# A change to a kernel

A Trainium2 kernel in Tile for eight cores. Each change is traced through the code before it is run; then its result is given, and at the end why.

## The inputs

From the reference program:

~~~python
D_MODEL = 1024
BATCH = 1
SEQ = 512
DEPTH = 2
HEAD_DIM = 64
ROPE_THETA = 10000.0
NORM_EPS = 1e-6
NEG_INF = -1e30
Q_BLOCK = 128
A_HEADS = 8
A_TOPK_MAX = 256
IDX_HEADS = 8
IDX_DIM = HEAD_DIM
B_HEADS = 4
B_VDIM = 2 * HEAD_DIM
SUBLN_EPS = 1e-5
C_HEADS = D_MODEL // HEAD_DIM
C_PATTERNS = ((128, 1), (512, 4), (2048, 16))
D_FF = ((8 * D_MODEL // 3 + 127) // 128) * 128
PLE_DIM = 256
N_EVEN = (DEPTH + 1) // 2
N_ODD = DEPTH // 2
EVEN_SPLITS = (
    A_HEADS * HEAD_DIM,
    HEAD_DIM,
    HEAD_DIM,
    IDX_HEADS * IDX_DIM,
    IDX_DIM,
    IDX_HEADS,
    2 * B_HEADS * HEAD_DIM,
    2 * B_HEADS * HEAD_DIM,
    B_HEADS * B_VDIM,
)
EVEN_IN = sum(EVEN_SPLITS)
EVEN_MIX_WIDTH = A_HEADS * HEAD_DIM + B_HEADS * B_VDIM
kernel_name = "hybrid_dsa_diff_dilated_macaron"
f32 = jnp.float32
_drawn_inputs = setup_float32
def setup_float32(seed: int = 0) -> dict:
    key = jax.random.key(0)
    ks = iter(jax.random.split(key, 32))
    def w(shape, fan_in):
        return jax.random.normal(next(ks), shape, f32) * (fan_in ** -0.5)
    def gain(shape):
        return 1.0 + 0.02 * jax.random.normal(next(ks), shape, f32)
    return {
        "x": jax.random.normal(next(ks), (BATCH, SEQ, D_MODEL), f32),
        "p": jax.random.normal(next(ks), (DEPTH, BATCH, SEQ, PLE_DIM), f32),
        "norm_ffn_a": gain((DEPTH, D_MODEL)),
        "ffn_a_wg": w((DEPTH, D_MODEL, D_FF), D_MODEL),
        "ffn_a_wu": w((DEPTH, D_MODEL, D_FF), D_MODEL),
        "ffn_a_wd": w((DEPTH, D_FF, D_MODEL), D_FF),
        "norm_mix": gain((DEPTH, D_MODEL)),
        "norm_ffn_b": gain((DEPTH, D_MODEL)),
        "ffn_b_wg": w((DEPTH, D_MODEL, D_FF), D_MODEL),
        "ffn_b_wu": w((DEPTH, D_MODEL, D_FF), D_MODEL),
        "ffn_b_wd": w((DEPTH, D_FF, D_MODEL), D_FF),
        "norm_ple": gain((DEPTH, D_MODEL)),
        "ple_gate": w((DEPTH, D_MODEL, D_MODEL), D_MODEL),
        "ple_proj": w((DEPTH, PLE_DIM, D_MODEL), PLE_DIM),
        "even_w_in": w((N_EVEN, D_MODEL, EVEN_IN), D_MODEL),
        "even_w_out": w((N_EVEN, EVEN_MIX_WIDTH, D_MODEL), EVEN_MIX_WIDTH),
        "diff_lambda_q1": 0.1 * jax.random.normal(next(ks), (N_EVEN, HEAD_DIM), f32),
        "diff_lambda_k1": 0.1 * jax.random.normal(next(ks), (N_EVEN, HEAD_DIM), f32),
        "diff_lambda_q2": 0.1 * jax.random.normal(next(ks), (N_EVEN, HEAD_DIM), f32),
        "diff_lambda_k2": 0.1 * jax.random.normal(next(ks), (N_EVEN, HEAD_DIM), f32),
        "diff_subln": gain((N_EVEN, B_VDIM)),
        "odd_w_in": w((N_ODD, D_MODEL, 3 * C_HEADS * HEAD_DIM), D_MODEL),
        "odd_w_out": w((N_ODD, C_HEADS * HEAD_DIM, D_MODEL), C_HEADS * HEAD_DIM),
        "final_norm": gain((D_MODEL,)),
    }
def setup_float32(seed=0):
    import zlib
    import numpy as np
    out = dict(_drawn_inputs(seed))
    spreads = {}
    factors = {'norm_ffn_a': 4.137,
     'norm_mix': 2.679,
     'norm_ffn_b': 6.581,
     'norm_ple': 64.0,
     'diff_subln': 19.969,
     'final_norm': 8.476}
    for name, (base, spread) in spreads.items():
        noise = np.random.default_rng([zlib.crc32(name.encode()), seed]).standard_normal(out[name].shape)
        drawn = base * np.exp(spread * noise) if base else spread * noise
        out[name] = __import__('jax').numpy.asarray(drawn.astype(out[name].dtype))
    for name, factor in factors.items():
        out[name] = (out[name] * factor).astype(out[name].dtype)
    return out
def setup_inputs():
    return {k: jnp.asarray(v).astype(jnp.bfloat16) for k, v in setup_float32(0).items()}
~~~

## The kernel

This version passes the check below. Parts that the changes do not touch are left out, as marked.

~~~python
import contextlib
import numpy as np
import ml_dtypes
from concourse import mybir
import concourse.bass as bass
F32 = mybir.dt.float32
F16 = mybir.dt.float16
BF16 = mybir.dt.bfloat16
ACT = mybir.ActivationFunctionType
ALU = mybir.AluOpType
AX = mybir.AxisListType
CORES = ("core_a", "core_b", "hbm")
T, D, NS, TC, G, C = 512, 1024, 2, 32, 4, 256
SK = 256
FF = 352
MW = [128, 128, 96]
NEG = -1e30
G8 = [list(range(8))]
LAMBDA_INIT = 0.8 - 0.6 * 1.0
LOADS = (
    ("fa0", 11.0, None),
    ("in0.0", 6.9, None),
# ... lines 23 to 37 left out
    def __init__(self, gen, clock, prio):
        self.gen, self.clock, self.prio = gen, clock, prio
        self.weight = self.need = self.cost = self.val = self.ret = None
        self.blocked = self.done = False
        self.waiters = []
def drive(roots, res, loads, fill):
# ... lines 44 to 53 left out
    def start(t):
        return t.clock if t.cost is None else max(t.clock, free.get(t.cost[0], 0.0))
    def rank(t):
        bulk = t.cost is not None and t.cost[2] == 0.0
        return start(t), bulk, bulk and t is not last, t.prio, t.clock
    while tasks:
# ... lines 60 to 69 left out
        if t.need is not None:
            k, n, waited = t.need
            res[k] -= n
            t.clock = max(t.clock, freed[k]) if waited else t.clock
            t.need = None
        elif t.cost is not None:
# ... lines 76 to 97 left out
        elif k == "join":
# ... lines 99 to 101 left out
            else:
                n.waiters.append(t)
                t.blocked = True
        elif k == "get":
# ... lines 106 to 115 left out
        elif k == "used":
            used.setdefault(req[1], []).append(t.clock)
        else:
            t.cost = req
def input_shard_spec():
    return {
        "ffn_a_wg": (None, None, CORES),
        "ffn_a_wu": (None, None, CORES),
        "ffn_a_wd": (None, CORES, None),
        "ffn_b_wg": (None, None, CORES),
        "ffn_b_wu": (None, None, CORES),
        "ffn_b_wd": (None, CORES, None),
    }
def _tables():
    bf = ml_dtypes.bfloat16
    inv = 1.0 / (10000.0 ** (np.arange(0, 64, 2, dtype=np.float32) / np.float32(64)))
    ang = np.arange(T, dtype=np.float32)[:, None] * inv[None, :].astype(np.float32)
    c, s = np.cos(ang), np.sin(ang)
    cc = np.concatenate([c, c], 1).reshape(NS, 8, TC, 64)
    ss = np.concatenate([-s, s], 1).reshape(NS, 8, TC, 64)
    rope = np.zeros((8, 4, TC, NS, 2, 64), np.float32)
    for cg in range(4):
        f = 0.125 if cg % 2 == 0 else 1.0
        rope[:, cg, :, :, 0] = cc.transpose(1, 2, 0, 3) * f
        rope[:, cg, :, :, 1] = ss.transpose(1, 2, 0, 3) * f
    i = np.arange(T)[:, None]
    j = np.arange(T)[None, :]
    causal = j <= i
    cnt = (causal & (i - j <= 128)).astype(np.float64) + (causal & (i % 4 == j % 4)) + (causal & (i % 16 == j % 16))
    m0 = np.where(causal, 0.0, NEG)
    m1 = np.where(cnt > 0, np.log(np.maximum(cnt, 1.0)), NEG)
    mk = np.zeros((8, 128, 5 * SK), bf)
    def put(col, m, s, keys):
        blk = m[s * SK : (s + 1) * SK][:, keys].reshape(SK, -1, 8, 2, TC // 2).transpose(0, 1, 3, 2, 4).reshape(8, TC, -1)
        hi = blk.astype(bf)
        lo = np.where(blk > NEG / 2, blk - hi.astype(np.float64), 0.0).astype(bf)
        mk[:, 0:TC, col : col + blk.shape[2]] = hi
        mk[:, TC : 2 * TC, col : col + blk.shape[2]] = lo
    put(0, m0, 0, slice(0, SK))
    put(SK, m0, 1, slice(SK, 2 * SK))
    put(2 * SK, m1, 0, slice(0, SK))
    put(3 * SK, m1, 1, slice(0, 2 * SK))
    r = np.arange(128)
    ii = (r[:, None] % 32 == r[None, :] % 32).astype(np.float32)
    mkl = ii.copy()
    mkl[64:] = 0.0
    sel = np.zeros((128, 2, 128), np.float32)
    for ch in range(2):
        sel[ch * 32 : ch * 32 + 32, ch] = ii[:32]
    cb = np.concatenate([mkl, sel.reshape(128, 256), np.eye(128)], 1).astype(bf)
    dp = np.zeros((2, 2, 32, 2, 32), np.float32)
    for a in range(2):
        for e in range(2):
            dp[a, e, :, a, :] = np.eye(32)
    c16 = dp.reshape(128, 64).astype(np.float16)
    c32 = np.concatenate([ii, np.eye(128)], 1).astype(np.float32)
    return rope.reshape(8 * 128, NS * 128), mk.reshape(8 * 128, 5 * SK), cb, c16, c32
def kernel(tc, ins, outs):
    nc = tc.nc
    pe, act, dve, pool_e, sp = nc.tensor, nc.scalar, nc.vector, nc.gpsimd, nc.sync
    rope_np, mk_np, cb_np, c16_np, c32_np = _tables()
    d_rope = nc.inline_tensor(rope_np, name="t_rope")
# ... lines 178 to 181 left out
    SYNC_DEP = mybir.DependencyInfo(mybir.DependencyClass.Sync, mybir.DependencyReason.DATA)
    with contextlib.ExitStack() as es:
        cst = es.enter_context(tc.sbuf_pool(name="cst", bufs=1))
        wts = es.enter_context(tc.sbuf_pool(name="wts", bufs=1))
        ap_ = es.enter_context(tc.sbuf_pool(name="actp", bufs=1))
        att = es.enter_context(tc.sbuf_pool(name="att", bufs=1))
        sm = es.enter_context(tc.sbuf_pool(name="sm", bufs=4))
        psp = es.enter_context(tc.psum_pool(name="psp", bufs=7))
        psw = es.enter_context(tc.psum_pool(name="psw", bufs=1))
        drm = es.enter_context(tc.tile_pool(name="drm", bufs=1, space=bass.MemoryType.DRAM))
        def ps(dt=F32, name="ps"):
            return psp.tile([128, 512 if dt == F32 else 1024], dt, name=name, tag="b")
        mark = [cst.tile([1, 1], F32, name=f"mark{s}") for s in range(NS)]
        for s in range(NS):
            m = pool_e.memset(mark[s][:], 0.0)
            tc.hold_ready_signals(G8, m.ins, stream=f"s{s}")
        h = [cst.tile([128, C], F32, name=f"h{s}") for s in range(NS)]
        xin = [cst.tile([128, C], BF16, name=f"xin{s}") for s in range(NS)]
        prow = cst.tile([TC, 2, NS, 256], BF16, name="prow")
        warm = cst.tile([128, 1], F32, name="warm")
        dve.memset(warm[:], 0.0)
        apid = act.partition_id()
        for s in range(NS):
            act.dma_start(out=xin[s][:], in_=ins["x"][0, bass.ds(apid * TC + s * SK, TC), :].rearrange("t (q c) -> q t c", q=G))
        rope = cst.tile([128, NS, 2, 64], F32, name="rope")
        act.activation(warm[:], warm[:], ACT.Exp)
        c32 = cst.tile([128, 512], F32, name="c32")
        sp.dma_start(out=c32[:, 0:256], in_=d_c32[:, :])
        gall = cst.tile([64, 128], BF16, name="gall")
        GN = ("norm_ffn_a", "norm_mix", "norm_ffn_b", "norm_ple")
        def load_gain(i):
            sp.dma_start(out=gall[i * 16 : i * 16 + 16, :], in_=ins[GN[i]][:, :].rearrange("l (k p) -> (l k) p", p=128))
# ... lines 214 to 217 left out
        c16 = cst.tile([128, 320], F16, name="c16")
        II32, ID32, II32m, ON32 = c32[:, 0:128], c32[:, 128:256], c32[:, 256:384], c32[:, 384:512]
# ... lines 220 to 223 left out
        dve.tensor_scalar(HALF16, ID32, 0.5, None, op0=ALU.mult)
        mhalf = cst.tile([128, 1], F32, name="mhalf")
# ... lines 226 to 228 left out
        def wdma(out, in_):
            d = sp.dma_start(out=out, in_=in_)
            n = min(depth[0], cap[0])
            if len(flight) >= n:
                tc.add_manual_dep(d.ins, flight[-n].ins.name, SYNC_DEP, reason="bounded loads in flight")
            flight.append(d)
        def load_ffn(which, layer):
            wg = wts.tile([128, 8, FF], BF16, name="wg", tag="wg", bufs=2)
            wu = wts.tile([128, 8, FF], BF16, name="wu", tag="wu", bufs=2)
            wd = wts.tile([128, 3, D], BF16, name="wd", tag="wd", bufs=2)
            sg = ins[f"ffn_{which}_wg"][layer].rearrange("(k p) f -> p k f", p=128)
            su = ins[f"ffn_{which}_wu"][layer].rearrange("(k p) f -> p k f", p=128)
            for k in range(0, 8, 4):
                wdma(wg[:, k : k + 4, :], sg[:, k : k + 4, :])
                wdma(wu[:, k : k + 4, :], su[:, k : k + 4, :])
                if len(flight) == 2:
                    pid = sp.partition_id()
                    sp.dma_start(out=rope[:].rearrange("p a b c -> p (a b c)"), in_=d_rope[bass.ds(pid * 128, 128), :])
                    rank.append(pid)
            sd = ins[f"ffn_{which}_wd"][layer]
            depth[0] = 2 if len(flight) == 4 else 3
            for k in range(2):
                wdma(wd[:, k, :], sd[k * 128 : k * 128 + 128, :])
            depth[0] = 3
            wdma(wd[0:96, 2, :], sd[256:352, :])
            return wg, wu, wd
        def load_mat(src, k, n, tag="w16", by_row=False):
            sr = src.rearrange("(k p) f -> p k f", p=128)
            cuts = [(c, min(1024, n - c)) for c in range(0, n, 1024)]
            chunks = [wts.tile([128, k, m], BF16, name=tag, tag=tag, bufs=4 if tag == "w16" else 1) for _, m in cuts]
            order = [(x, i) for i in range(k) for x in range(len(cuts))] if by_row else [(x, i) for x in range(len(cuts)) for i in range(k)]
            for x, i in order:
                c, m = cuts[x]
                wdma(chunks[x][:, i, :], sr[:, i, c : c + m])
            return chunks
        W = {}
        W["fa0"] = load_ffn("a", 0)
        pid = rank[0]
        depth[0] = 4
        W["in0"] = load_mat(ins["even_w_in"][0], 8, 2760, by_row=True)
        depth[0] = 3
        wdma(DP16, d_c16[:, :])
        mk = cst.tile([128, 5 * SK], BF16, name="mk")
        wdma(mk[:], d_mk[bass.ds(pid * 128, 128), :])
        cb = cst.tile([128, 512], BF16, name="cb")
        wdma(cb[:], d_cb[:, :])
        MKL, SELb, IDb = cb[:, 0:128], cb[:, 128:384].rearrange("p (c n) -> p c n", c=2), cb[:, 384:512]
        gfin = cst.tile([128, C], BF16, name="gfin")
        lqk = cst.tile([128, 4, 64], BF16, name="lqk")
        for i, n in enumerate(("diff_lambda_q1", "diff_lambda_k1", "diff_lambda_q2", "diff_lambda_k2")):
            wdma(lqk[:, i, :], ins[n][0].partition_broadcast(128))
        subl = cst.tile([128, 1], BF16, name="subl")
        wdma(subl[:], ins["diff_subln"][0].rearrange("(d o) -> d o", o=1))
        W["out0"] = load_mat(ins["even_w_out"][0], 8, 1024)
        W["fb0"] = load_ffn("b", 0)
        for L in range(2):
            for s in range(NS):
                wdma(prow[:, L, s, :], ins["p"][L, 0, bass.ds(pid * TC + s * SK, TC), :])
        W["pp0"] = load_mat(ins["ple_proj"][0], 2, 1024, "pp")
        cap[0] = 2
# ... lines 289 to 300 left out
        g16 = cst.tile([64, 128], F32, name="g16")
        gTa = cst.tile([128, 8, 2, G], F32, name="gTa")
        def gains():
            yield "D", 0.15, 0.1
            dve.tensor_copy(g16[:], gall[:])
            yield GET
            yield "P", 0.15, 0.15
            ptg = ps(name="ptg")
            pe.transpose(ptg[:, 0:64], g16[:], ID32[0:64, 0:64])
            yield "D", 0.25, 0.1
            dve.tensor_copy(gTa[:], ptg[:, 0:64].rearrange("p (i q j) -> p i j q", q=G, j=2))
            dve.tensor_scalar(gTa[:, 6:8], gTa[:, 6:8], 0.5, None, op0=ALU.mult)
            yield PUT
        gT = {(n, l): gTa[:, i * 2 + l] for i, n in enumerate(GN) for l in range(2)}
        selb = []
        for s in range(NS):
            t_ = att.tile([128, (s + 1) * 128], BF16, name=f"selb{s}")
            pool_e.memset(t_[:], 0.0)
            selb.append(t_)
        coef = cst.tile([128, 1], F32, name="coef")
        dpc = cst.tile([128, 64], F16, name="dpc")
        dve.memset(coef[:], 1.0)
        subs = cst.tile([128, 1], F32, name="subs")
        GET = ("get", "psum", 1)
        PUT = ("put", "psum", 1)
        ORDER_DEP = mybir.DependencyInfo(mybir.DependencyClass.NoSync, mybir.DependencyReason.DATA)
        turn = []
        def in_turn(*insts):
            for i in insts:
                if turn:
                    tc.add_manual_dep(i.ins, turn[-1].ins.name, ORDER_DEP, reason="issue order on Pool")
                turn.append(i)
        def open_behind(s, ap):
            m = pool_e.tensor_copy(mark[s][:], ap)
            in_turn(m)
            tc.hold_ready_signals(G8, m.ins, stream=f"s{s}")
        pend = [None] * NS
        def landed(s, po):
            def upd():
                yield "D", 0.35, 0.1
                dve.tensor_copy(h[s][:], po)
            pend[s] = (po, (yield "fork", upd(), -0.5))
        vlast = [None] * NS
        Dn = [ap_.tile([128, 128], F16, name=f"Dn{s}") for s in range(NS)]
        def rstd(s, opens=False, over=None):
            yield "A", 0.4, 0.2
            junk = ap_.tile([128, C], BF16, name="junk", bufs=2)
            ss = sm.tile([128, 1], F32, name=f"ss{s}")
            act.activation(junk[:], h[s][:] if pend[s] is None else pend[s][0], ACT.Square, accum_out=ss[:])
            if pend[s] is not None:
                yield "join", pend[s][1]
# ... lines 352 to 356 left out
            if over is not None:
                yield "D", 0.08, 0.1
                rv = sm.tile([128, 1], F32, name=f"rv{s}", bufs=1)
                dve.reciprocal(rv[:], over[:])
            yield GET
            yield "P", 0.14, 0.15
            pm = ps(name="pm")
            pe.matmul(pm[:, 0:1], lhsT=II32m, rhs=ss[:], start=True, stop=True)
            yield "D", 0.1, 0.1
            v = sm.tile([128, 1], F32, name=f"v{s}")
# ... lines 367 to 373 left out
            r = sm.tile([128, 1], F32, name=f"r{s}")
            in_turn(pool_e.tensor_tensor(out=r[:], in0=v[:], in1=mhalf[:], op=ALU.pow))
            return r
        def norm_T(s, g, opens=True):
            h16 = ap_.tile([128, C], F16, name=f"h16_{s}")
            def half(after):
                if after is not None:
                    yield "join", after[1]
                yield "G", 0.45, 0.1
                in_turn(pool_e.tensor_copy(h16[:], h[s][:]))
# ... lines 384 to 389 left out
        def norm_own(s, g, opens=True):
            yield "A", 0.3, 0.1
            h16 = ap_.tile([128, C], F16, name=f"h16_{s}")
            act.copy(h16[:], pend[s][0])
            rt = yield "fork", rstd(s, opens, vlast[s])
            return (yield from turned(s, h16, g)), rt
        def turned(s, h16, g):
# ... lines 397 to 402 left out
            hT = ap_.tile([128, 2, 128], F16, name=f"hT{s}")
# ... lines 404 to 411 left out
        def kt_own(hT, k):
            q, j = k // 2, k % 2
            return hT[:, j, q * TC : (q + 1) * TC]
        def own_mm(po, hT, w, cols, nk=8):
            width = max(sum(n for _, n, _ in rngs) for rngs in cols)
            for k in range(nk):
                if k % 2 == 0:
                    yield "P", width / 512 * 0.53, 0.0, 32
                own_k(po, hT, w, cols, k, nk)
        def own_k(po, hT, w, cols, k, nk=8):
            if True:
                for cg, rngs in enumerate(cols):
                    for x, (o, n, off) in enumerate(rngs):
                        first = x == 0
                        while n > 0:
                            m = min(n, 1024 - o % 1024)
                            pe.matmul(po[cg * TC : (cg + 1) * TC, off : off + m], lhsT=kt_own(hT, k), rhs=w[o // 1024][:, k, o % 1024 : o % 1024 + m], start=(k == 0 and first), stop=(k == nk - 1), skip_group_check=(m < n or not first or len(rngs) > 1))
                            o, n, off, first = o + m, n - m, off + m, False
        def ffn(s, wname, g):
            wg, wu, wd = W[wname]
            hT = yield from norm_T(s, g, wname != "fa0")
            al = ap_.tile([128, 8, 2, 128], F16, name=f"al{s}", tag=f"ex{s}")
# ... lines 434 to 438 left out
            hf = ap_.tile([128, 3, SK], F16, name=f"hf{s}")
            def post(m, gu):
                yield "A", 0.3, 0.15
                n = MW[m]
                th = ap_.tile([128, 256], F32, name="th", bufs=2)
# ... lines 444 to 448 left out
                sl = ap_.tile([128, 256], F32, name="sl", bufs=2)
# ... lines 450 to 469 left out
            rso = ap_.tile([128, 8, C], F16, name=f"rso{s}")
            def evac(S2, pd, e):
                yield "AD"[e], 0.3, 0.1
                (act.copy, dve.tensor_copy)[e](rso[:, S2, :], pd)
                return None
            def down(pd, i, S, ms):
                for m in ms:
                    for q in range(G):
                        pe.matmul(pd[q * TC : (q + 1) * TC, i * C : (i + 1) * C], lhsT=hf[0 : MW[m], m, S * TC : (S + 1) * TC], rhs=wd[0 : MW[m], m, q * C : (q + 1) * C], start=(m == 0), stop=(m == 2))
            def last(e1, e2):
                yield "join", e1
                yield "join", e2
                yield PUT
# ... lines 483 to 491 left out
            for s2 in range(4):
# ... lines 493 to 498 left out
                for i in range(2):
                    S = s2 * 2 + i
# ... lines 501 to 507 left out
            rsi = ap_.tile([128, 8, C], F16, name=f"rsi{s}", tag=f"ex{s}")
# ... lines 509 to 521 left out
        def rope_tile(xv, n0, n1, nh, outs_, s, r):
            yield "D", 2.1 * nh / 8, 0.1
            a = ap_.tile([128, nh, 64], F32, name=f"ra{nh}", tag=f"ra{nh}")
            b = ap_.tile([128, nh, 64], F32, name=f"rb{nh}")
            P = n1 - n0
            dve.scalar_tensor_tensor(out=a[n0:n1], in0=xv, scalar=r[n0:n1], in1=rope[n0:n1, s, 0, :].unsqueeze(1).broadcast_to([P, nh, 64]), op0=ALU.mult, op1=ALU.mult)
            for x in range(2):
                d0, s0 = x * 32, (1 - x) * 32
                dve.scalar_tensor_tensor(out=b[n0:n1, :, d0 : d0 + 32], in0=xv[:, :, s0 : s0 + 32], scalar=r[n0:n1], in1=rope[n0:n1, s, 1, d0 : d0 + 32].unsqueeze(1).broadcast_to([P, nh, 32]), op0=ALU.mult, op1=ALU.mult)
            for o in outs_:
                dve.tensor_tensor(out=o, in0=a[n0:n1], in1=b[n0:n1], op=ALU.add)
        def rope_k(x, out, s):
            yield "G", 1.2, 0.1
            a = ap_.tile([128, 64], F32, name=f"ka{s}")
            b = ap_.tile([128, 64], F32, name=f"kb{s}")
            in_turn(pool_e.tensor_tensor(out=a[:], in0=x[:], in1=rope[:, s, 0, :], op=ALU.mult))
            for h0 in range(2):
                d0, s0 = h0 * 32, (1 - h0) * 32
                in_turn(pool_e.tensor_tensor(out=b[:, d0 : d0 + 32], in0=x[:, s0 : s0 + 32], in1=rope[:, s, 1, d0 : d0 + 32], op=ALU.mult))
            for d in range(2):
                in_turn(pool_e.tensor_tensor(out=out[:, d, :], in0=a[:], in1=b[:], op=ALU.add))
        def tr4(x16):
            yield GET
            yield "P", 0.3, 0.15
            pt = ps(F16, name="ptq")
            for hp in range(4):
                pe.transpose(pt[:, hp * 128 : hp * 128 + 128], x16[:, hp * 128 : hp * 128 + 128], ID16)
            return pt[:, 0:512].rearrange("p (a c t) -> p a c t", a=4, c=G)
        def scores(s, q_of, i, K, slot_of, mask=None):
            yield "P", (0.38 if mask else 0.16) + 0.13 * s * (2 if mask else 1), 0.15, 32
            S = ps(name="S")
# ... lines 553 to 563 left out
        def head(s, q_of, i, K, slot_of, mask, n, eng, pv):
# ... lines 565 to 568 left out
            S = yield from scores(s, q_of, i, K, slot_of, mask)
            yield "D", 0.33 * (s + 1), 0.1
            nm = sm.tile([128, 1], F32, name=f"nm{s}", bufs=4)
            dve.tensor_reduce(out=nm[:], in_=S[:, 0:nk], axis=AX.X, op=ALU.max, negate=True)
            yield "A", 0.2 + 0.2 * (s + 1), 0.15
            P = ap_.tile([128, nk], F16, name=f"P{s}", bufs=3)
            sum_ = sm.tile([128, 1], F32, name=f"sum{s}", bufs=4)
# ... lines 576 to 578 left out
            ri = sm.tile([128, 1], F32, name=f"ri{s}", bufs=4)
            dve.reciprocal(ri[:], sum_[:])
            yield "A", 0.26, 0.1
            Dm = ap_.tile([128, n], F16, name=f"D{n}", bufs=4)
            act.activation(Dm[:], ID16 if n == 128 else dpc[:], ACT.Copy, scale=ri[:])
            yield GET
            yield "P", 0.08 * nkt, 0.15
            pt = ps(name="ptp")
            for kt in range(nkt):
                pe.matmul(pt[:, kt * n : kt * n + n], lhsT=P[:, kt * 128 : kt * 128 + 128], rhs=Dm[:], start=True, stop=True)
            PT = ap_.tile([128, nkt * n], F16, name=f"PT{n}{s}", bufs=2)
            e = i % 2 if eng is None else eng
            yield "AD"[e], 0.2 + nkt * n / 512 * 0.4, 0.1
            (act.copy, dve.tensor_copy)[e](PT[:], pt[:, 0 : nkt * n])
            yield PUT
            yield "P", 0.08 * nkt, 0.1
            pv(i, PT)
            yield "put", f"h{s}", 1
        def out_proj(s, mT, w):
            yield GET
            yield "P", 0.53, 0.01
            po = ps(name="po")
            pe.matmul(po[:, 0:C], lhsT=ID32, rhs=h[s][:], start=True, stop=False, skip_group_check=True)
            yield "P", 1.05, 0.15, 32
            for k in range(8):
                for q in range(G):
                    pe.matmul(po[q * TC : (q + 1) * TC, 0:C], lhsT=mT[:, k, :], rhs=w[0][:, k, q * C : (q + 1) * C], start=False, stop=(k == 7), skip_group_check=True)
            yield from landed(s, po[:, 0:C])
        Kt = {0: [None, None], 1: [None, None]}
        Vt = {0: [None, None], 1: [None, None]}
        def transfer(busy, lat):
            yield "X", busy, lat
        def kv_gather(s, L, Ks, nslot, Vparts):
            K = att.tile([128, 8, nslot, TC], F16, name=f"K{L}{s}", tag=f"K{s}")
            Vs = [att.tile([128, 2, n], F16, name=f"V{L}{s}{i}", tag=f"V{s}{i}") for i, (_, n, _) in enumerate(Vparts)]
            with tc.collective(replica_groups=G8, shared_outs=[K[:]] + [v[:] for v in Vs], sems=1 + len(Vs), stream=f"s{s}") as cc:
                i0 = cc.remote_dma_broadcast_einops(K[:], Ks[:], remote_sem=cc.sems[0], repeat="R p s c -> S p R s c")
                iv = []
                for i, (src, n, g) in enumerate(Vparts):
                    m = n // g
                    incs = [cc.remote_dma_broadcast_einops(Vs[i][:, :, x * m : x * m + m], src(x), remote_sem=cc.sems[1 + i], repeat="R (k p) c -> S (R p) k c", sizes={"k": 2}) for x in range(g)]
                    iv.append(sum(incs))
                in_turn(*cc.triggers)
                cc.wait_inc(cc.sems[0], i0, acquire=[K[:]])
                for i, x in enumerate(iv):
                    cc.wait_inc(cc.sems[1 + i], x, acquire=[Vs[i][:]])
            Kt[L][s], Vt[L][s] = K, Vs
        def topk(s, Sc):
            yield "A", 0.35, 0.1
            nc_ = (s + 1) * SK // 2
            isc = ap_.tile([64, nc_], F32, name=f"isc{s}")
            act.copy(isc[:, 0:nc_], Sc[0:64, 0:nc_])
            yield PUT
            Lst = ap_.tile([64, 128], F32, name=f"Lst{s}")
            wk = ap_.tile([64, nc_], F32, name=f"wk{s}")
            for r in range(16):
                yield "D", 0.2 + 0.13 * s, 0.15
                cur = isc if r == 0 else wk
                dve.max(out=Lst[:, r * 8 : r * 8 + 8], in_=cur[:, 0:nc_])
                if r < 15:
                    yield "D", 0.2 + 0.13 * s, 0.15
                    dve.match_replace(out=wk[:, 0:nc_], in_to_replace=Lst[:, r * 8 : r * 8 + 8], in_values=cur[:, 0:nc_], imm_value=-3e38)
            yield GET
            yield "P", 0.1, 0.15
            ptl = ps(name="ptl")
            pe.transpose(ptl[:, 0:64], Lst[:], ID32[0:64, 0:64])
            yield "A", 0.25, 0.15
            LT = ap_.tile([128, 2, 2, 32], F32, name=f"LT{s}")
            act.copy(LT[:], ptl[:, 0:64].rearrange("p (c q) -> p c q", c=2).unsqueeze(2).broadcast_to([128, 2, 2, 32]))
            yield PUT
            yield GET
            yield "P", 0.2, 0.15
            pab = ps(name="pab")
            for c in range(2):
                pe.transpose(pab[0:64, c * 128 : c * 128 + 128], LT[:, c].rearrange("p a b -> p (a b)"), ID32)
            yield "A", 0.3, 0.15
            AB = ap_.tile([64, 2, 128], F32, name=f"AB{s}")
            act.copy(AB[:].rearrange("p a b -> p (a b)"), pab[0:64, 0:256])
            yield PUT
            yield "D", 1.2, 0.1
            mn = ap_.tile([64, 129], F32, name=f"mn{s}")
            dve.tensor_tensor(out=mn[:, 0:127], in0=AB[:, 0, 0:127], in1=AB[:, 1, 126::-1], op=ALU.min)
            dve.tensor_copy(mn[:, 127:129], AB[:, :, 127])
            thr = sm.tile([64, 1], F32, name=f"thr{s}", bufs=1)
            dve.tensor_reduce(out=thr[:], in_=mn[:], axis=AX.X, op=ALU.max)
            dve.tensor_scalar(thr[:], thr[:], -1e29, None, op0=ALU.max)
            dve.tensor_scalar(selb[s][0:64, :], isc[:, 0:nc_], thr[:], NEG, op0=ALU.is_lt, op1=ALU.mult)
        def mixer0(s):
            nk = (s + 1) * SK
            nkt = 2 * (s + 1)
            nc_ = nk // 2
            w = W["in0"]
            hT, rt = yield from norm_own(s, gT["norm_mix", 0])
            P1COLS = [[(0, 512, 0)], [(640, 512, 0)], [(1224, 512, 0)], [(1736, 512, 0)]]
            P2COLS = [[(2248, 128, 0), (576, 64, 128)], [(2376, 128, 0), (512, 64, 128)], [(2504, 128, 0), (1152, 64, 128)], [(2632, 128, 0), (1152, 64, 128)]]
            yield "get", "burst", 1
            yield "get", "psum", 3
            p1, p2, p4 = ps(name="p1"), ps(name="p2"), ps(name="p4")
            if s == 0:
                for k in range(8):
# ... lines 679 to 681 left out
                    own_k(p1, hT, w, P1COLS, k)
            else:
                yield "weight", "in0"
                yield from own_mm(p2, hT, w, P2COLS)
            def side():
                r = yield "join", rt
                kk16 = ap_.tile([128, 2, 64], F16, name=f"kk16{s}")
                yield "A", 0.25, 0.1
                xk = ap_.tile([128, 64], F32, name=f"xk{s}")
# ... lines 691 to 693 left out
                V16 = ap_.tile([128, 256], F16, name=f"V16{s}")
                act.activation(V16[:, 0:128], p2[:, 0:128], ACT.Copy, scale=r[:])
                act.activation(V16[0:32, 128:256].rearrange("p (a b) -> p a b", a=2), p2[0:32, 128:192].unsqueeze(1).broadcast_to([32, 2, 64]), ACT.Copy, scale=r[0:32])
                yield PUT
                yield "join", rk
                yield GET
                yield "P", 0.15, 0.15
                ptk = ps(F16, name="ptk")
                pe.transpose(ptk[:, 0:128], kk16[:].rearrange("p a b -> p (a b)"), ID16)
                yield "A", 0.2, 0.1
                Ks = ap_.tile([128, 6, TC], F16, name=f"Ks{s}")
                act.copy(Ks[:, 4:6, :], ptk[:, 0:128].rearrange("p (a b) -> p a b", a=4)[:, 1:4:2, :])
                yield PUT
                return Ks, V16
            sd = yield "fork", side()
            if s > 0:
                yield from own_mm(p1, hT, w, P1COLS)
            yield "P", 0.2, 0.1, 32
            for k in range(8):
                for g_ in range(4):
                    pe.matmul(p4[g_ * TC : (g_ + 1) * TC, 0:2], lhsT=kt_own(hT, k), rhs=w[1][:, k, 192 + g_ : 200 : 4], start=(k == 0), stop=(k == 7))
            yield "used", "in0"
            yield "put", "burst", 1
            x1 = ap_.tile([128, 512], F16, name=f"x16{s}")
# ... lines 718 to 722 left out
            yield "A", 0.3, 0.1
            act.copy(Ks[:, 0:4, :], t1[:, :, 3, :])
            kv_gather(s, 0, Ks, 6, [(lambda x: V16[x * TC : (x + 1) * TC, 0:128], 512, 4), (lambda x: V16[0:TC, 128:256], 128, 1)])
            kx = yield "fork", transfer(2.0, 1.0)
            yield "A", 0.45, 0.1
            qT = att.tile([128, 3, 4, TC], F16, name=f"qT{s}", tag=f"qT{s}")
            act.copy(qT[:], t1[:, :, 0:3, :].rearrange("p a c t -> p c a t"))
            yield PUT
            wi = sm.tile([128, 2], F32, name=f"wi{s}", bufs=1)
            dve.tensor_scalar(wi[:], p4[:, 0:2], r[:], None, op0=ALU.mult)
            yield PUT
            yield "join", kx
            K, V = Kt[0], Vt[0]
            wII = ap_.tile([128, 2, 32], F16, name=f"wII{s}")
            yield "D", 0.25, 0.1
            for i in range(2):
                dve.tensor_scalar(wII[:, i, :], II32[:, 0:32], wi[:, i : i + 1], None, op0=ALU.mult)
            rls = []
            for i in range(2):
                yield GET
                S = yield from scores(s, lambda hp: qT[:, 1, hp, :], i, K, lambda hp: 5)
                yield "A", 0.2 + 0.2 * (s + 1), 0.15
                rl = ap_.tile([128, nk], F16, name=f"rl{s}{i}")
                act.activation(rl[:], S[:, 0:nk], ACT.Relu)
                yield PUT
                rls.append(rl)
            yield GET
            yield "P", 0.35 * (s + 1), 0.15
            sc = ps(name="sc")
            for c in range(2):
                o = sc[c * 32 : c * 32 + 32, 0:nc_]
                masked = s == 0 or c == 1
                for i in range(2):
                    pe.matmul(o, lhsT=wII[:, i, :], rhs=rls[i][:, c * nc_ : (c + 1) * nc_], start=(i == 0), stop=(i == 1 and not masked))
                if masked:
                    mo = c * nc_ if s == 0 else SK
                    pe.matmul(o, lhsT=MKL[:, 0:32], rhs=mk[:, mo : mo + nc_], start=False, stop=True)
            tk = yield "fork", topk(s, sc), -0.5
            mT = att.tile([128, 8, TC], F16, name=f"mT{s}")
            def heads_b():
                yield GET
                OB = ps(name="OB")
                def pv(i, PT):
                    for hp2 in range(2):
                        hp = i * 2 + hp2
                        for kt in range(nkt):
                            pe.matmul(OB[:, hp * TC : (hp + 1) * TC], lhsT=V[kt // 2][0][:, kt % 2, hp * 128 : hp * 128 + 128], rhs=PT[:, kt * 64 + hp2 * TC : kt * 64 + (hp2 + 1) * TC], start=(kt == 0), stop=(kt == nkt - 1))
                def b_mask(s2):
                    return [(MKL, mk[:, s * SK : (s + 1) * SK], 0, SK)] if s2 == s else []
                hs = []
                for i in range(2):
                    hs.append((yield "fork", head(s, lambda hp: qT[:, 2, hp, :], i, K, lambda hp: hp, b_mask, 64, 0, pv)))
                for x in hs:
                    yield "join", x
                yield "A", 0.25, 0.15
                sq = ap_.tile([128, 128], F32, name=f"sq{s}")
                act.activation(sq[:], OB[:, 0:128], ACT.Square)
                yield GET
                yield "P", 0.2, 0.15
                pv_ = ps(name="pv")
                pe.matmul(pv_[:, 0:1], lhsT=sq[:], rhs=ON32[:, 0:1], start=True, stop=True)
                yield "D", 0.1, 0.1
                v2 = sm.tile([128, 1], F32, name=f"v2{s}", bufs=1)
# ... lines 786 to 788 left out
                r2 = sm.tile([128, 1], F32, name=f"r2{s}", bufs=1)
                in_turn(pool_e.tensor_tensor(out=r2[:], in0=v2[:], in1=mhalf[:], op=ALU.pow))
                yield "D", 0.2, 0.1
                dg = ap_.tile([128, 128], F32, name=f"dg{s}")
                dve.tensor_scalar(dg[:], ID32, r2[:], None, op0=ALU.mult)
                yield GET
                yield "P", 0.25, 0.15
                pv2 = ps(name="pv2")
                pe.matmul(pv2[:, 0:128], lhsT=ON32, rhs=dg[:], start=True, stop=True)
                yield "A", 0.25, 0.15
                vv_ = ap_.tile([128, 128], F32, name=f"vv2{s}")
                act.activation(vv_[:], pv2[:, 0:128], ACT.Copy, scale=128.0)
                yield PUT
                yield "D", 0.25, 0.1
                dve.scalar_tensor_tensor(out=mT[:, 4:8, :].rearrange("p a b -> p (a b)"), in0=OB[:, 0:128], scalar=subs[:], in1=vv_[:], op0=ALU.mult, op1=ALU.mult)
                yield PUT
            hb = yield "fork", heads_b()
            yield "join", tk
            yield GET
            OA = ps(name="OA")
            def a_mask(s2):
                if s == 0:
                    return [(SELb[:, 0, :], selb[s][:], 0, 128), (SELb[:, 1, :], selb[s][:], 128, 256)]
                return [(SELb[:, s2, :], selb[s][:], 0, SK)]
            def pva(i, PT):
                for kt in range(nkt):
                    pe.matmul(OA[:, i * 128 : i * 128 + 128], lhsT=V[kt // 2][1][:, kt % 2, :], rhs=PT[:, kt * 128 : kt * 128 + 128], start=(kt == 0), stop=(kt == nkt - 1))
            hs = []
            for i in range(2):
                hs.append((yield "fork", head(s, lambda hp: qT[:, 0, hp, :], i, K, lambda hp: 4, a_mask, 128, None, pva)))
            for x in hs:
                yield "join", x
            yield "A", 0.3, 0.1
            oav = OA[:, 0:256].rearrange("p (a b) -> p a b", a=4)
            for e in range(2):
                (dve.tensor_copy, act.copy)[e](mT[e * 64 : e * 64 + 64, 0:4, :], oav[e * 64 : e * 64 + 64, :, e * TC : (e + 1) * TC])
            yield PUT
            yield "join", hb
# ... lines 827 to 829 left out
        def mixer1(s):
# ... lines 831 to 835 left out
            yield "get", "psum", 2
            p1, p2 = ps(name="p1"), ps(name="p2")
            yield from own_mm(p1, hT, w, [[(0, 512, 0)], [(1024, 512, 0)], [(512, 512, 0)], [(1536, 512, 0)]])
            x1 = ap_.tile([128, 512], F16, name=f"x16{s}")
            V16 = ap_.tile([128, 256], F16, name=f"V16{s}")
            def vside():
                yield from own_mm(p2, hT, w, [[(2048 + g_ * 256, 256, 0)] for g_ in range(G)])
                yield "used", "in1"
                yield "put", "burst", 1
                r = yield "join", rt
                yield "A", 0.35, 0.1
                act.activation(V16[:], p2[:, 0:256], ACT.Copy, scale=r[:])
                yield PUT
# ... lines 849 to 854 left out
            Ks = ap_.tile([128, 8, TC], F16, name=f"Ksb{s}")
            for x in range(2):
                (act.copy, dve.tensor_copy)[x](Ks[:, x * 4 : x * 4 + 4, :], t1[:, :, 1 + 2 * x, :])
            yield "join", vs
            kv_gather(s, 1, Ks, 8, [(lambda x: V16[x * TC : (x + 1) * TC, :], 512, 2), (lambda x: V16[(x + 2) * TC : (x + 3) * TC, :], 512, 2)])
            kx = yield "fork", transfer(2.9, 0.4)
            yield "A", 0.3, 0.1
            qT = att.tile([128, 2, 4, TC], F16, name=f"qTb{s}", tag=f"qT{s}")
# ... lines 863 to 865 left out
            K, V = Kt[1], Vt[1]
            def mask(s2):
                o = 2 * SK if s == 0 else 3 * SK + s2 * SK
                return [(MKL, mk[:, o : o + SK], 0, SK)]
            mT = att.tile([128, 8, TC], F16, name=f"mT{s}")
            yield GET
            O = ps(name="O")
            qsel = lambda hp: qT[:, hp // 4, hp % 4, :]
            def pv(i, PT):
                for hp2 in range(2):
                    hp = i * 2 + hp2
                    for kt in range(nkt):
                        pe.matmul(O[:, hp * 64 : hp * 64 + 64], lhsT=V[kt // 2][hp // 4][:, kt % 2, (hp % 4) * 128 : (hp % 4) * 128 + 128], rhs=PT[:, kt * 128 + hp2 * 64 : kt * 128 + hp2 * 64 + 64], start=(kt == 0), stop=(kt == nkt - 1))
# ... lines 879 to 891 left out
        def ple_pre(s, L):
# ... lines 893 to 898 left out
            t_ = cst.tile([128, 2, TC], BF16, name=f"pT{s}{L}")
# ... lines 900 to 910 left out
        def ple(s, L):
# ... lines 912 to 919 left out
            th = ap_.tile([128, C], F32, name="th", bufs=2)
            act.activation(th[:], pg[:, 0:C], ACT.Tanh, scale=r[:])
            yield "D", 0.8, 0.1
            t2 = ap_.tile([128, C], F32, name="sl", bufs=2)
            dve.scalar_tensor_tensor(out=t2[:], in0=th[:], scalar=1.0, in1=pg[:, C : 2 * C], op0=ALU.add, op1=ALU.mult)
            dve.scalar_tensor_tensor(out=h[s][:], in0=t2[:], scalar=0.5, in1=h[s][:], op0=ALU.mult, op1=ALU.add)
            yield PUT
        def final(s):
            r = yield from rstd(s, True)
            yield "D", 0.4, 0.1
            y = ap_.tile([128, C], BF16, name=f"y{s}")
            dve.scalar_tensor_tensor(out=y[:], in0=h[s][:], scalar=r[:], in1=gfin[:], op0=ALU.mult, op1=ALU.mult)
            ya = att.tile([128, 8, C], BF16, name=f"ya{s}", tag=f"K{s}")
            with tc.collective(replica_groups=G8, shared_outs=[ya[:]], sems=1, stream=f"s{s}") as cc:
                inc = cc.remote_dma_broadcast_einops(ya[:], y[:], remote_sem=cc.sems[0], repeat="R p f -> S p R f")
                in_turn(*cc.triggers)
                cc.wait_inc(cc.sems[0], inc, acquire=[ya[:]])
            ov = outs[0][0, s * SK : (s + 1) * SK, :].rearrange("(r t) (q c) -> q t r c", r=8, q=G)
            for q in range(G):
                (sp, act)[q % 2 if s == NS - 1 else 0].dma_start(out=ov[q], in_=ya[q * TC : (q + 1) * TC])
        def stream(s):
            yield "prio", 0.0 + s * 0.5
            yield from ffn(s, "fa0", gT["norm_ffn_a", 0])
            yield "prio", 2.0 + s * 0.5
            yield from mixer0(s)
            yield "prio", 4.0 + s * 0.5
            yield from ffn(s, "fb0", gT["norm_ffn_b", 0])
            yield "prio", 6.0 + s * 0.5
            yield from ple(s, 0)
            yield "prio", 8.0 + s * 0.5
            yield from ffn(s, "fa1", gT["norm_ffn_a", 1])
            yield "prio", 10.0 + s * 0.5
            yield from mixer1(s)
            yield "prio", 12.0 + s * 0.5
            yield from ffn(s, "fb1", gT["norm_ffn_b", 1])
            yield "prio", 14.0 + s * 0.5
            yield from ple(s, 1)
            yield "prio", 16.0 + s * 0.5
            yield from final(s)
        def setup():
            lp = sm.tile([128, 2, 64], F32, name="lp", bufs=1)
            yield "D", 0.4, 0.1
            dve.tensor_tensor(out=lp[:], in0=lqk[:, 0:4:2, :], in1=lqk[:, 1:4:2, :], op=ALU.mult)
            ls = sm.tile([128, 2], F32, name="ls", bufs=1)
            dve.tensor_reduce(out=ls[:], in_=lp[:], axis=AX.X, op=ALU.add)
            le = sm.tile([128, 2], F32, name="le", bufs=1)
            yield "A", 0.1, 0.1
            act.activation(le[:], ls[:], ACT.Exp)
            yield "D", 0.6, 0.1
            nlam = sm.tile([128, 1], F32, name="nlam", bufs=1)
            dve.tensor_tensor(out=nlam[:], in0=le[:, 1:2], in1=le[:, 0:1], op=ALU.subtract)
            dve.tensor_scalar(nlam[:], nlam[:], -LAMBDA_INIT, None, op0=ALU.add)
            for a in range(2):
                dve.tensor_copy(coef[a * 64 + 32 : a * 64 + 64], nlam[a * 64 + 32 : a * 64 + 64])
            dve.tensor_scalar(dpc[:], DP16, coef[:], None, op0=ALU.mult)
            dve.tensor_scalar(subs[:], subl[:], 1.0 - LAMBDA_INIT, None, op0=ALU.mult)
        dummy = psw.tile([128, 512], F32, name="dummy")
        def fill(gap, at):
            if gap > 0.6:
                for _ in range(int(gap * (0.75 if at > 16.0 else 0.35) / 0.12)):
                    pe.matmul(dummy[:, 0:256], lhsT=ID16, rhs=c16f, start=True, stop=True)
        ET = mybir.EngineType
        with tc.manual_schedule(engines={ET.PE, ET.Activation, ET.DVE}):
            drive([(gains(), 4.6, -1.0), (stream(0), 3.6, 0.0), (stream(1), 4.1, 1.0), (setup(), 38.0, 2.0)], {"psum": 7, "h0": 3, "h1": 3, "burst": 1}, LOADS, fill)
~~~

## The check

Each version is built for the chip and then run in the instruction-level simulator with its race detector on. The run must end, and the outputs must be finite and agree with the reference within bounds. A version can fail by a data race, a semaphore race, a deadlock, NaN or inf, wrong values, a read of memory that it has not written, or a refusal by the build. The simulator fills memory that was never written with NaN and refuses most reads of bytes that still belong to an earlier tile. Tile gives a tile its slot at its first write; tiles of one tag take their slots in the order in which the code first writes them, while other ready work may be reordered; a deadlock over slots is found when the kernel is built.

## Change 1, to the kernel above

~~~diff
--- before.py
+++ after.py
@@ -159,10 +159,10 @@
     ii = (r[:, None] % 32 == r[None, :] % 32).astype(np.float32)
     mkl = ii.copy()
     mkl[64:] = 0.0
-    sel = np.zeros((128, 2, 128), np.float32)
-    for ch in range(2):
+    sel = np.zeros((128, 4, 128), np.float32)
+    for ch in range(4):
         sel[ch * 32 : ch * 32 + 32, ch] = ii[:32]
-    cb = np.concatenate([mkl, sel.reshape(128, 256), np.eye(128)], 1).astype(bf)
+    cb = np.concatenate([mkl, sel.reshape(128, 512), np.eye(128)], 1).astype(bf)
     dp = np.zeros((2, 2, 32, 2, 32), np.float32)
     for a in range(2):
         for e in range(2):
@@ -270,9 +270,9 @@
         wdma(DP16, d_c16[:, :])
         mk = cst.tile([128, 5 * SK], BF16, name="mk")
         wdma(mk[:], d_mk[bass.ds(pid * 128, 128), :])
-        cb = cst.tile([128, 512], BF16, name="cb")
+        cb = cst.tile([128, 768], BF16, name="cb")
         wdma(cb[:], d_cb[:, :])
-        MKL, SELb, IDb = cb[:, 0:128], cb[:, 128:384].rearrange("p (c n) -> p c n", c=2), cb[:, 384:512]
+        MKL, SELb, IDb = cb[:, 0:128], cb[:, 128:640].rearrange("p (c n) -> p c n", c=4), cb[:, 640:768]
         gfin = cst.tile([128, C], BF16, name="gfin")
         lqk = cst.tile([128, 4, 64], BF16, name="lqk")
         for i, n in enumerate(("diff_lambda_q1", "diff_lambda_k1", "diff_lambda_q2", "diff_lambda_k2")):
@@ -314,9 +314,7 @@
         gT = {(n, l): gTa[:, i * 2 + l] for i, n in enumerate(GN) for l in range(2)}
         selb = []
         for s in range(NS):
-            t_ = att.tile([128, (s + 1) * 128], BF16, name=f"selb{s}")
-            pool_e.memset(t_[:], 0.0)
-            selb.append(t_)
+            selb.append(att.tile([128, (s + 1) * 64], BF16, name=f"selb{s}"))
         coef = cst.tile([128, 1], F32, name="coef")
         dpc = cst.tile([128, 64], F16, name="dpc")
         dve.memset(coef[:], 1.0)
@@ -624,49 +622,65 @@
                     cc.wait_inc(cc.sems[1 + i], x, acquire=[Vs[i][:]])
             Kt[L][s], Vt[L][s] = K, Vs
         def topk(s, Sc):
-            yield "A", 0.35, 0.1
-            nc_ = (s + 1) * SK // 2
-            isc = ap_.tile([64, nc_], F32, name=f"isc{s}")
-            act.copy(isc[:, 0:nc_], Sc[0:64, 0:nc_])
-            yield PUT
-            Lst = ap_.tile([64, 128], F32, name=f"Lst{s}")
-            wk = ap_.tile([64, nc_], F32, name=f"wk{s}")
-            for r in range(16):
-                yield "D", 0.2 + 0.13 * s, 0.15
+            yield "A", 0.3, 0.1
+            L = (s + 1) * SK // 4
+            isc = ap_.tile([128, L], F32, name=f"isc{s}")
+            act.copy(isc[:], Sc[:, 0:L])
+            yield PUT
+            Lst = ap_.tile([128, L], F32, name=f"Lst{s}")
+            wk = ap_.tile([128, L], F32, name=f"wk{s}")
+            for r in range(L // 8):
+                yield "D", 0.13 + 0.07 * s, 0.15
                 cur = isc if r == 0 else wk
-                dve.max(out=Lst[:, r * 8 : r * 8 + 8], in_=cur[:, 0:nc_])
-                if r < 15:
-                    yield "D", 0.2 + 0.13 * s, 0.15
-                    dve.match_replace(out=wk[:, 0:nc_], in_to_replace=Lst[:, r * 8 : r * 8 + 8], in_values=cur[:, 0:nc_], imm_value=-3e38)
-            yield GET
-            yield "P", 0.1, 0.15
-            ptl = ps(name="ptl")
-            pe.transpose(ptl[:, 0:64], Lst[:], ID32[0:64, 0:64])
+                dve.max(out=Lst[:, r * 8 : r * 8 + 8], in_=cur[:])
+                if r < L // 8 - 1:
+                    yield "D", 0.13 + 0.07 * s, 0.15
+                    dve.match_replace(out=wk[:], in_to_replace=Lst[:, r * 8 : r * 8 + 8], in_values=cur[:], imm_value=-3e38)
+            yield GET
+            yield "P", 0.15 + 0.15 * s, 0.15, 32
+            pq = ps(name="pq")
+            for c in range(4):
+                g, e = c // 2, c % 2
+                pe.matmul(pq[g * 32 : g * 32 + 32, e * L : e * L + L], lhsT=II32[c * 32 : c * 32 + 32, 0:32], rhs=Lst[c * 32 : c * 32 + 32, :], start=True, stop=True, skip_group_check=True)
             yield "A", 0.25, 0.15
-            LT = ap_.tile([128, 2, 2, 32], F32, name=f"LT{s}")
-            act.copy(LT[:], ptl[:, 0:64].rearrange("p (c q) -> p c q", c=2).unsqueeze(2).broadcast_to([128, 2, 2, 32]))
-            yield PUT
-            yield GET
-            yield "P", 0.2, 0.15
+            B2 = ap_.tile([64, L], F32, name=f"B2{s}")
+            act.copy(B2[:], pq[0:64, L : 2 * L])
+            bm = [ap_.tile([64, 128], F32, name=f"bm{s}{x}") for x in range(2)]
+            yield "D", 0.26, 0.15
+            Br = B2[:, L - 1 :: -1]
+            dve.tensor_tensor(out=bm[0][:, 0:L], in0=pq[0:64, 0:L], in1=Br, op=ALU.max)
+            if L == 64:
+                dve.tensor_tensor(out=bm[0][:, 64:128], in0=pq[0:64, 0:L], in1=Br, op=ALU.min)
+            yield PUT
+            x = 0
+            for d in (64, 32, 16, 8, 4, 2, 1)[L == 64 :]:
+                yield "D", 0.26, 0.15
+                src, dst = [t_[:].rearrange("p (n e d) -> p n e d", e=2, d=d) for t_ in (bm[x], bm[1 - x])]
+                dve.tensor_tensor(out=dst[:, :, 0, :], in0=src[:, :, 0, :], in1=src[:, :, 1, :], op=ALU.max)
+                dve.tensor_tensor(out=dst[:, :, 1, :], in0=src[:, :, 0, :], in1=src[:, :, 1, :], op=ALU.min)
+                x = 1 - x
+            M = bm[x]
+            yield GET
+            yield "P", 0.3, 0.15
             pab = ps(name="pab")
             for c in range(2):
-                pe.transpose(pab[0:64, c * 128 : c * 128 + 128], LT[:, c].rearrange("p a b -> p (a b)"), ID32)
+                pe.matmul(pab[:, c * 128 : c * 128 + 128], lhsT=II32[c * 32 : c * 32 + 32, :], rhs=M[c * 32 : c * 32 + 32, :], start=True, stop=True)
             yield "A", 0.3, 0.15
-            AB = ap_.tile([64, 2, 128], F32, name=f"AB{s}")
-            act.copy(AB[:].rearrange("p a b -> p (a b)"), pab[0:64, 0:256])
-            yield PUT
-            yield "D", 1.2, 0.1
-            mn = ap_.tile([64, 129], F32, name=f"mn{s}")
+            AB = ap_.tile([128, 2, 128], F32, name=f"AB{s}")
+            act.copy(AB[:].rearrange("p a b -> p (a b)"), pab[:, 0:256])
+            yield PUT
+            yield "D", 0.8, 0.1
+            mn = ap_.tile([128, 129], F32, name=f"mn{s}")
             dve.tensor_tensor(out=mn[:, 0:127], in0=AB[:, 0, 0:127], in1=AB[:, 1, 126::-1], op=ALU.min)
             dve.tensor_copy(mn[:, 127:129], AB[:, :, 127])
-            thr = sm.tile([64, 1], F32, name=f"thr{s}", bufs=1)
+            thr = sm.tile([128, 1], F32, name=f"thr{s}", bufs=1)
             dve.tensor_reduce(out=thr[:], in_=mn[:], axis=AX.X, op=ALU.max)
             dve.tensor_scalar(thr[:], thr[:], -1e29, None, op0=ALU.max)
-            dve.tensor_scalar(selb[s][0:64, :], isc[:, 0:nc_], thr[:], NEG, op0=ALU.is_lt, op1=ALU.mult)
+            dve.tensor_scalar(selb[s][:], isc[:], thr[:], NEG, op0=ALU.is_lt, op1=ALU.mult)
         def mixer0(s):
             nk = (s + 1) * SK
             nkt = 2 * (s + 1)
-            nc_ = nk // 2
+            nc_ = nk // 4
             w = W["in0"]
             hT, rt = yield from norm_own(s, gT["norm_mix", 0])
             P1COLS = [[(0, 512, 0)], [(640, 512, 0)], [(1224, 512, 0)], [(1736, 512, 0)]]
@@ -749,13 +763,13 @@
             yield GET
             yield "P", 0.35 * (s + 1), 0.15
             sc = ps(name="sc")
-            for c in range(2):
+            for c in range(4):
                 o = sc[c * 32 : c * 32 + 32, 0:nc_]
-                masked = s == 0 or c == 1
+                masked = s == 0 or c > 1
                 for i in range(2):
                     pe.matmul(o, lhsT=wII[:, i, :], rhs=rls[i][:, c * nc_ : (c + 1) * nc_], start=(i == 0), stop=(i == 1 and not masked))
                 if masked:
-                    mo = c * nc_ if s == 0 else SK
+                    mo = c * nc_ if s == 0 else SK + (c - 2) * nc_
                     pe.matmul(o, lhsT=MKL[:, 0:32], rhs=mk[:, mo : mo + nc_], start=False, stop=True)
             tk = yield "fork", topk(s, sc), -0.5
             mT = att.tile([128, 8, TC], F16, name=f"mT{s}")
@@ -807,9 +821,8 @@
             yield GET
             OA = ps(name="OA")
             def a_mask(s2):
-                if s == 0:
-                    return [(SELb[:, 0, :], selb[s][:], 0, 128), (SELb[:, 1, :], selb[s][:], 128, 256)]
-                return [(SELb[:, s2, :], selb[s][:], 0, SK)]
+                n = SK // nc_
+                return [(SELb[:, s2 * n * s + x, :], selb[s][:], x * nc_, (x + 1) * nc_) for x in range(n)]
             def pva(i, PT):
                 for kt in range(nkt):
                     pe.matmul(OA[:, i * 128 : i * 128 + 128], lhsT=V[kt // 2][1][:, kt % 2, :], rhs=PT[:, kt * 128 : kt * 128 + 128], start=(kt == 0), stop=(kt == nkt - 1))
~~~

### Trace

1. The diff in order.
   - `_tables`: `sel` grows from 2 to 4 selector blocks, so `cb_np` becomes 128+512+128 = 768 columns.
   - The `cb` tile becomes 768 wide and `MKL`, `SELb`, `IDb` are recut.
   - `selb[s]` becomes 64 or 128 columns wide and its Pool memset goes.
   - `topk` is rewritten: `isc`, `Lst`, `wk` on 128 partitions; PSUM tile `pq`; new `B2`, `bm`; `pab`, `AB`, `mn`, `thr` on 128 partitions; `ptl` and `LT` go.
   - `mixer0`: `nc_ = nk // 4`, four score chunks in `sc`, a new mask offset.
   - `a_mask` returns pieces of `nc_` columns. No semaphore call changes.

2. Constants. `MKL` is 0:128, `SELb` 128:640 (4 × 128), `IDb` 640:768. `sel[ch*32:ch*32+32, ch] = ii[:32]` fills ch 0 to 3, so block ch picks rows 32ch to 32ch+31. The widths agree with the `cb` tile, and `cb` grows by 512 bytes a partition. `isc`, `Lst` at s=0, and `selb` shrink while `bm` and `B2` grow by under 3 KiB; the total cannot be formed from the printed lines.

3. Scores. At s=0, nk=256 and `nc_`=64. The chunks c=0..3 write `sc[32c:32c+32, 0:64]` from `rls` columns 64c to 64c+63, all masked, with `mo` = 0, 64, 128, 192. At s=1, `nc_`=128; chunks 0 and 1 hold the first 256 keys and need no mask, while c=2 gives `mo`=256 and c=3 gives 384, inside the second mask block. Each chunk is one accumulation group in its own 32-partition quadrant, so one group's `start` does not clear another's bits. The stationary and moving operands there span all 128 partitions, so there is one row tile.

4. Do the masks still reach the right keys? For s=0, n = 256//64 = 4 and the index is x = 0..3 over columns 64x to 64x+63. For s=1, n=2 and the index is `s2 * 2 + x`: 0, 1 for the first 256 keys and 2, 3 for the second. That is the chunk order of step 3. The loop that consumes the list in `scores` is partly left out; the old s=0 case already passed two pieces.

5. Is `selb` read before it is written without the memset? `dve.tensor_scalar(selb[s][:], isc[:], thr[:], ...)` covers all 128 partitions and every column, and `a_mask` is used after `yield "join", tk`. The foreign rows of a selector give 0 × -1e30, which is finite. No unwritten byte is read.

6. Sorting. s=0: L=64, 8 rounds of eight maxima write `Lst` 0:64; `wk` is written at r=0 before r=1 reads it. s=1: L=128, 16 rounds; the last writes 120:128. All elements of a chunk come out in descending order, and the -3e38 fill never has to be taken.

7. Merge. `Br` is `B2` reversed. At L=64 the maximum fills `bm[0]` 0:64 and the minimum 64:128, then d=32..1 makes six passes. At L=128 the maximum of A[i] and B[127-i] is the bitonic top 128, then d=64..1 makes seven. Each pass writes all 128 columns of the other buffer, and `M = bm[x]` is the last one written. The first operations read one PSUM input and one SBUF input, which VectorE may do; later ones have two SBUF inputs, both at partition 0.

8. Threshold. `mn` takes min(A[i], B[126-i]) for i=0..126 together with A[127] and B[127]; its maximum is the 128th largest of the two lists, as before. `II32[c*32:c*32+32, :]` copies group c's rows into all four quadrants, so `thr` matches the four chunks of `isc`. The arithmetic closes.

9. Slots of PSUM. `sc` is put after the copy to `isc`; `pq` has one GET and one PUT, `pab` one each. The sequence balances as the old `ptl`/`pab` pair did.

10. Now the PE operands of `pq`. For c=0..3, `lhsT=II32[c * 32 : c * 32 + 32, 0:32]` and `rhs=Lst[c * 32 : c * 32 + 32, :]` start at partitions 0, 32, 64, 96 with K=32. The Trainium skill's TensorE page allows those starts and says the row tile follows from them, and that matmuls on distinct row groups run concurrently, about 4 ns apart in start. The outputs are c=0: partitions 0-31, columns 0:L; c=1: the same partitions, columns L:2L; c=2 and c=3: partitions 32-63 likewise. `pq` is one bank of 512 fp32.

11. Does anything keep c=0 and c=1 apart? Both write bank `pq`, quadrant 0, from row tiles 0 and 32. The columns are disjoint, but the PSUM page states that two TensorE writes from different row tiles of one tiling mode into one bank × quadrant raise a collision, with error 1004 at four or more fp32 columns; here there are 64 or 128. Different row tiles of one tiling mode may not write one bank × quadrant at the same time, and software has to order them. The loop `for c in range(4)` has no yield, dependency or semaphore between its matmuls. In-order completion on the PE does not help, since overlapping streams are what collide. `skip_group_check=True` concerns only the group check.

12. Does Tile order them by itself? Its dependency tracking leaves two TensorE instructions in queue order only, which is enough except across row tiles; a PSUM tile for each row tile is one cure. Here four row tiles share `pq`, so the exception applies.

13. `pab` repeats it: c=0 uses rows 0-31 and c=1 rows 32-63, M=128, each writing all four quadrants of one bank at columns 0:128 and 128:256, back to back. The removed code transposed `LT` with all 128 partitions as contraction, a single row tile, and `ptl` was one transpose of 64 rows; the change removes that protection.

14. Other places. `start=True` at c=1 clears the bits of c=0 in `pq`, but nothing accumulates after that, so the data stays. The identity products meet -1e30 only, so no 0 × inf arises. `B2` is copied by ScalarE while VectorE also reads `pq`, but VectorE needs `B2` first through `Br`, which orders the two reads.

15. Weighing. Indices, selection arithmetic, writes before reads and slot counts all close. What stays open is the concurrent TensorE writes of different row tiles into one bank, first in `pq` at s=0 and then in `pab`, with no line ordering them. The forecast is a PSUM bank conflict reported as a race; the remaining doubt is whether the race detector models row tiles, in which case the values would come out right.

Verdict before the run: it fails with a data race (chance of passing: 35 in 100).

### Result

The version failed with a data race.

~~~text
concourse.bass_interp.WorkerRaceCondition: Worker process crashed during simulation: 2 (exit code 1), 3 (exit code 1), 5 (exit code 1), 6 (exit code 1), 7 (exit code 1)
Worker 2 raised bass_rust.PsumBankConflict: PSUM bank conflict (core 1): PE WRITE(pq_1354) and the earlier PE WRITE(pq_1354) both use PSUM bank 2, partitions 0-31, and nothing orders them: the earlier instruction is PE instruction #1395 and engine PE is only synchronized with PE instructions through #1387. PSUM collision: two Tensor Engine matmuls from different row tiles (stationary operands at SBUF partitions 0 and 32, tiling mode 32x32) write the same PSUM bank quadrant (partitions 0-31 and 0-31) without ordering. The PE array runs different row tiles of one tiling mode concurrently; on trn [cut]
Prior Instruction I-1355 :  PE Matmult wait:S[DVE_88]>=83 out=[dt.float32@pq_1354_set:[[512, 32], [1, 64]]] in=[dt.float32@Lst0_1253_set:[[64, 32], [1, 64]], dt.float32@c32_138_set:[[512, 32], [1, 32]]] start_tensor_calc=True stop_tensor_calc=True tile_size=(32, 32) tile_position=(0, 0)  layer=timed_kernel
Current Instruction I-1356 :  PE Matmult out=[dt.float32@pq_1354_set+64:[[512, 32], [1, 64]]] in=[dt.float32@Lst0_1253_set+2048:[[64, 32], [1, 64]], dt.float32@c32_138_set+16384:[[512, 32], [1, 32]]] start_tensor_calc=True stop_tensor_calc=True tile_size=(32, 32) tile_position=(32, 0)  layer=timed_kernel
Prior Instruction Traceback:
File "kernel.py", line 996, in kernel
drive([(gains(), 4.6, -1.0), (stream(0), 3.6, 0.0), (stream(1), 4.1, 1.0), (setup(), 38.0, 2.0)], {"psum": 7, "h0": 3, "h1": 3, "burst": 1}, LOADS, fill)
File "kernel.py", line 86, in drive
req = t.gen.send(t.val)
File "kernel.py", line 644, in topk
pe.matmul(pq[g * 32 : g * 32 + 32, e * L : e * L + L], lhsT=II32[c * 32 : c * 32 + 32, 0:32], r
~~~

## Trying a fix

Step 11 already found this fault. The prior instruction I-1355 is c=0 at tile position (0, 0), the current I-1356 is c=1 at (32, 0); both write `pq_1354`, bank 2, partitions 0-31. The message is cut after "on trn". Step 13's `pab` pair needs the same cure.

~~~diff
--- before.py
+++ after.py
@@ -642,5 +642,5 @@
             for c in range(4):
                 g, e = c // 2, c % 2
-                pe.matmul(pq[g * 32 : g * 32 + 32, e * L : e * L + L], lhsT=II32[c * 32 : c * 32 + 32, 0:32], rhs=Lst[c * 32 : c * 32 + 32, :], start=True, stop=True, skip_group_check=True)
+                pe.matmul(pq[g * 32 : g * 32 + 32, e * L : e * L + L], lhsT=ID32[:, c * 32 : c * 32 + 32], rhs=Lst[:], start=True, stop=True, skip_group_check=True)
             yield "A", 0.25, 0.15
             B2 = ap_.tile([64, L], F32, name=f"B2{s}")
@@ -661,12 +661,14 @@
                 x = 1 - x
             M = bm[x]
-            yield GET
+            yield "get", "psum", 2
             yield "P", 0.3, 0.15
-            pab = ps(name="pab")
+            pab = [ps(name=f"pab{c}") for c in range(2)]
             for c in range(2):
-                pe.matmul(pab[:, c * 128 : c * 128 + 128], lhsT=II32[c * 32 : c * 32 + 32, :], rhs=M[c * 32 : c * 32 + 32, :], start=True, stop=True)
+                pe.matmul(pab[c][:, 0:128], lhsT=II32[c * 32 : c * 32 + 32, :], rhs=M[c * 32 : c * 32 + 32, :], start=True, stop=True)
             yield "A", 0.3, 0.15
             AB = ap_.tile([128, 2, 128], F32, name=f"AB{s}")
-            act.copy(AB[:].rearrange("p a b -> p (a b)"), pab[:, 0:256])
+            for c in range(2):
+                act.copy(AB[:, c, :], pab[c][:, 0:128])
+            yield PUT
             yield PUT
             yield "D", 0.8, 0.1
~~~

`ID32[:, c * 32 : c * 32 + 32]` selects the same rows of `Lst` with all 128 partitions contracted, so `pq` sees one row tile; the foreign rows add zero times finite scores. The two `pab` tiles are live together and therefore in different banks. New risk: two slots are taken at once, matched by two `PUT`, while `topk` holds none. SBUF use does not change. A fault hidden behind `pq`, or a bank conflict elsewhere, is the remaining doubt. Chance of passing: 85 in 100.

The patched version passed the check.

The run confirms that the check passes with `ID32[:, c * 32 : c * 32 + 32]` against all of `Lst` and with one PSUM tile per `pab` product; it was not run on a chip. The patch cures the fault. It gives up the four row tiles in `pq`, and `pab` now holds two of the seven PSUM slots instead of one. The `pab` hunk was not tested alone.

## Why change 1 failed

The PSUM page of the Trainium skill gives the rule: two TensorE writes from different row tiles of one tiling mode into one bank and quadrant collide unless ordered, even at disjoint columns. Tile adds only queue order. Before the change `LT` was contracted over all 128 partitions and `ptl` was one transpose, so each tile saw one row tile. A chip would be harmed: the page measures error 1004 from four columns up, and here there are 64.

The trace in hindsight. Step 11 decided it, and steps 10 and 12 support it.

Step 14 is false in "The identity products meet -1e30 only": the `II32` products in `pq` and `pab` multiply ordinary finite scores too, and `selb` holds 0 as well as -1e30. Its conclusion, no 0 × inf, is not affected.

Step 13's second fault in `pab` is real by the same rule, though no run reported it; the patched version gives each of the two row tiles a PSUM tile of its own. Step 4 leaned on the partly left-out `scores`, and said so. The result settles step 15's doubt whether the detector models row tiles: it does.

To carry over. When a change slices matmul operands into pieces of fewer than 128 partitions, compare the start partitions of all matmuls writing one PSUM bank quadrant: different row tiles of one tiling mode need separate banks or quadrants, an ordering, or one start partition, as in one contraction over the whole height.
